# A change to a kernel

A Trainium2 kernel in raw Bass. Each change is traced through the code before it is run; then its result is given, and at the end why.

## The inputs

From the reference program:

~~~python
D_MODEL = 1024
BATCH = 1
SEQ = 256
DEPTH = 2
CONV_DIM = 512
CONV_WIDTH = 3
NSA_HEADS = 8
NSA_GROUPS = 2
HEADS_PER_GROUP = NSA_HEADS // NSA_GROUPS
HEAD_DIM = 64
ROT_DIM = HEAD_DIM // 4
ROPE_THETA = 500000.0
CMP_BLOCK = 32
CMP_STRIDE = 16
CMP_HIDDEN = 256
SLC_BLOCK = 64
N_SELECT = 16
WINDOW = 512
MEM_LEN = 256
MEM_HEADS = 4
MEM_HEAD_DIM = 128
D_FF = 2816
Q_BLOCK = 128
EPS = 1e-6
NEG = -1e30
BIG = 1e30
SPLIT_SIZES = (CONV_DIM, CONV_DIM, CONV_DIM, NSA_HEADS * HEAD_DIM, 6 * NSA_GROUPS * HEAD_DIM, 3 * NSA_HEADS, MEM_HEADS * MEM_HEAD_DIM, 3 * D_MODEL)
MIX_IN = 3 * CONV_DIM + NSA_HEADS * HEAD_DIM + 6 * NSA_GROUPS * HEAD_DIM + 3 * NSA_HEADS + MEM_HEADS * MEM_HEAD_DIM + 3 * D_MODEL
RMS_EPS = 1e-6
SSD_HEAD_DIM = 64
SSD_D_INNER = D_MODEL
SSD_HEADS = SSD_D_INNER // SSD_HEAD_DIM
SSD_GROUPS = 4
SSD_D_STATE = 128
SSD_CONV = 4
SSD_CHUNK = 256
SSD_CONV_DIM = SSD_D_INNER + 2 * SSD_GROUPS * SSD_D_STATE
DIL_HEAD_DIM = 64
DIL_HEADS_PER_GROUP = 8
def setup_inputs(seed=0):
    out = dict(first_inputs(seed))
    for name, value in second_inputs(seed + 1).items():
        if name != "x":
            out[name + "_2"] = value
    return out
def setup_inputs(seed=0):
    import zlib
    import numpy as np
    out = dict(_drawn_inputs(seed))
    spreads = {}
    factors = {'mem_norm': 6.194,
     'cmp_pos_k': 8.0,
     'cmp_k_b1': 31.362,
     'cmp_v_b1': 8.0,
     'even_conv_b_2': 8.0,
     'even_ssd_norm_w_2': 2.826,
     'even_q_norm_2': 8.0,
     'even_k_norm_2': 8.0,
     'odd_norm_w_2': 8.0,
     'odd_q_norm_2': 8.0,
     'odd_k_norm_2': 8.0}
    for name, (base, spread) in spreads.items():
        noise = np.random.default_rng([zlib.crc32(name.encode()), seed]).standard_normal(out[name].shape)
        drawn = base * np.exp(spread * noise) if base else spread * noise
        out[name] = jnp.asarray(drawn.astype(out[name].dtype))
    for name, factor in factors.items():
        out[name] = (out[name] * factor).astype(out[name].dtype)
    return out
~~~

## The kernel

This version passes the check below. Parts that the changes do not touch are left out, as marked.

~~~python
from contextlib import ExitStack
import concourse.bass as bass
import numpy as np
from concourse import mybir
F32 = mybir.dt.float32
F32R = mybir.dt.float32r
I32 = mybir.dt.int32
ALU = mybir.AluOpType
ACT = mybir.ActivationFunctionType
AX = mybir.AxisListType
P = 128
SEQ, NT = 256, 2
D, KD = 1024, 8
# ... lines 14 to 103 left out
    for kind, first, n in (("gate", U_GATE, N_GATE), ("branch", U_BRANCH, N_BRANCH)):
# ... lines 105 to 116 left out
    kind, at = place(u)
# ... lines 118 to 128 left out
def occupants(units, used, before):
# ... lines 130 to 132 left out
    for u in units:
# ... lines 134 to 136 left out
        free_at.append(max(last[place(u)] + 1, 1 - HIGHS))
# ... lines 138 to 150 left out
EVEN_UNITS = [("dil", h, 0) for h in range(8)]
ODD_UNITS = [("moba", p, 0) for p in range(MOBA_H // 2)]
Y_STEPS = (7, 8, 10, 12)
LAG = {"mix": 2, "dil": 2, "moba": 1}
SCORE_BUFFERS = 3
BRANCHES = {"nsa": 2, "mem": 1, "dil": 3, "moba": 2}
# ... lines 157 to 161 left out
class Jobs:
# ... lines 163 to 180 left out
    def attention(self, tag, units):
        lag, outputs = LAG[tag], 0
        for s in range(len(units) + lag + 1):
            if s < len(units):
                for b in range(BRANCHES[units[s][0]]):
# ... lines 186 to 189 left out
            if 0 <= s - lag < len(units):
                for b in range(BRANCHES[units[s - lag][0]]):
                    self.add("T", "PT", tag, s - lag, b)
            if s > lag and units[s - lag - 1][2] == 0:
                if tag == "mix":
                    self.put(4 + outputs % 2, "PV", tag, s - lag - 1)
                else:
                    self.add("Y", "PV", tag, s - lag - 1)
# ... lines 198 to 216 left out
    for kind, at in MIX_TILES:
        j.add("G", kind, at)
    for kind, at in ROPED:
# ... lines 220 to 236 left out
def tail_jobs():
# ... lines 238 to 249 left out
    for n in range(12):
        j.add("T", "qkT", "dil", n)
# ... lines 252 to 262 left out
    j.attention("dil", EVEN_UNITS)
# ... lines 264 to 272 left out
    for s in range(MOBA_H // 2):
        for b in range(2):
            j.add("G", "S", "moba", s, b)
            j.add("T", "PT", "moba", s, b)
        j.put(4 + s % 2, "og", s)
        j.put(6 + s % 2, "PV", "moba", s)
# ... lines 279 to 283 left out
CONST = {
    "ident": P, "inv": 1, "causal": 384, "dil0": 384, "dil1": 384, "dil2": 384, "reach": 384,
    "cmp_add": 2 * NCMP, "cmp_one": 2 * NCMP, "upto": P, "ones": P, "rotate": P,
    "cos2": 2 * ROT, "sin2": 2 * ROT, "pair": 2 * NCMP,
# ... lines 288 to 303 left out
def build(nc, weights, par, par2, const, posts, x_in, mem_in, pos_in, out):
    ctx = ExitStack()
    with ctx:
# ... lines 307 to 315 left out
        full = [sem(f"full{b}") for b in range(8)]
        free = [sem(f"free{b}") for b in range(8)]
        lay = [0]
        class Job:
            def __init__(self, *name, plus=0):
                part = FRONT if name in FRONT.number else LAYER if name in LAYER.number else TAIL
                self.at, n = part.number[name]
                self.bank = psum[:, self.at, :]
                layers_done = DEPTH if part is TAIL else lay[0]
                before = 0 if part is FRONT else layers_done * LAYER.count[self.at] + FRONT.count[self.at]
                self.round = before + n + plus
                self.full, self.free = full[self.at], free[self.at]
            def wait_empty(self, eng):
                eng.wait_ge(self.free, self.round + 1)
            def wait_full(self, eng):
                eng.wait_ge(self.full, self.round + 1)
            def wait_emptied(self, eng):
                eng.wait_ge(self.free, self.round + 2)
# ... lines 334 to 377 left out
            ks = slice(4 * half, 4 * half + 4)
            eng.tensor_tensor(hL[:, i, ks, :], h_whole[:, i, ks, :], hH[:, i, ks, :].bitcast(F32), ALU.subtract)\
                .then_inc(nL_ready[i], 1)
        def two_names(name, shape):
            with nc.sbuf_tensor(name, shape, F32) as plain:
                pass
            return plain, sb(name + "_r", shape, F32R)
        ring, ring_r = two_names("ring", [P, SLOTS, CHUNK])
        cst_at, n_const = columns(CONST)
        par_at, n_par = columns(PARAM)
        par2_at, n_par2 = columns(PARAM2)
        cst = sb("cst", [P, n_const])
        pars = sb("pars", [P, DEPTH * n_par])
        pl = sb("pl", [P, n_par])
        p2 = sb("p2", [P, n_par2])
        def C(name):
            return cst[:, cst_at[name][0]:cst_at[name][1]]
        def A(name):
            return pl[:, par_at[name][0]:par_at[name][1]]
        def A2(name):
            return p2[:, par2_at[name][0]:par2_at[name][1]]
        ident = C("ident")
        x = sb("x", [P, NT, D])
        low_high, low_high_r = two_names("xs", [P, 2 * NT, D])
        xs, xs_r = low_high[:, 0:NT, :], low_high_r[:, 0:NT, :]
        hH_buffer = low_high_r[:, NT:2 * NT, :].rearrange("p i n -> p (i n)")
        gpost, gpost_r = two_names("gpost", [P, 2, D])
        small = sb("small", [P, 96])
        eps, eps4 = small[:, 0:1], small[:, 1:2]
        ss, std, rstd = small[:, 2:4], small[:, 4:6], small[:, 6:8]
        pss, pstd, prstd = small[:, 8:10], small[:, 10:12], small[:, 12:14]
        pss2 = small[:, 53:55]
        mx3 = small[:, 16:28].rearrange("p (u n) -> p u n", u=2)
        nmx = small[:, 28:36].rearrange("p (u n) -> p u n", u=2)
        sm = small[:, 36:44].rearrange("p (u n) -> p u n", u=2)
        rs = small[:, 44:52].rearrange("p (u n) -> p u n", u=2)
        act, act_r = two_names("act", [P, 2, 2, SEQ])
        sil, gT = act[:, 0], act[:, 1]
        Sb = sb("Sb", [P, 2, 3 * 384])
        PTs, PTs_r = two_names("PTs", [P, 2, 3 * 384])
# ... lines 418 to 423 stand in the diff
            def __init__(self, ap, size):
                self.ap, self.size, self.at = ap, size, 0
            def take(self, *shape):
                n = int(np.prod(shape))
                a, self.at = self.at, self.at + n
                assert self.at <= self.size, self.at
                names = "abcd"[:len(shape)]
                return self.ap[:, a:a + n].rearrange(
                    f"p ({' '.join(names)}) -> p {' '.join(names)}", **dict(zip(names, shape)))
        r1 = Space(region[:, :], REGION)
        sg = r1.take(KD * 3, SEQ)
        memT = r1.take(KD, SEQ)
        cos_angle, sin_angle = r1.take(SEQ), r1.take(SEQ)
        at_y = r1.at
        yconvT, ynsaT, ymemT = r1.take(CF, SEQ), r1.take(4, SEQ), r1.take(4, SEQ)
        hmT = region[:, r1.at - 8 * SEQ:r1.at].rearrange("p (k t) -> p k t", k=KD)
        at_q = r1.at
        ropes = r1.take(2, 6, SEQ)
        rope_in, rope_out = ropes[:, 0], ropes[:, 1]
        mergedT = ropes.rearrange("p a b t -> p (a b) t")[:, 0:KD, :]
        hk, hv = r1.take(2, 2 * NCMP), r1.take(2, 2, 4, 32)
        kcT, vc = r1.take(2, NCMP), r1.take(2, HD)
        vtok, gate = r1.take(NT, 2 * P), r1.take(NT, 24)
        at_mk = r1.at
        mkT, mv = r1.take(4, SEQ), r1.take(NT, 512)
        at_g = r1.at
        qmT = r1.take(4, SEQ)
        cs, cstat = r1.take(NT, NHEAD, NCMP), r1.take(4, NT * NHEAD)
        Pc, PcT = r1.take(NT, NHEAD, 32), r1.take(2, SEQ)
        at_h = r1.at
        mt = PcT
        s1 = Space(Sflat, 2304)
        usb, cu, cacc = s1.take(2, SEQ), s1.take(2, SEQ + 2), s1.take(2, SEQ)
        cosT, sinT = s1.take(SEQ), s1.take(SEQ)
        s2 = Space(PTflat, 2304)
        rt = s2.take(2, 2, SEQ)
        flat = s2.take(2, 16, 2, NCMP)
        r2 = Space(region[:, :], REGION)
        first_highs = r2.take(12, SEQ)
# ... lines 463 to 471 left out
        Z = gpost
# ... lines 473 to 598 left out
        def unit_base(tag):
            return {"mix": lay[0] * len(MIX_UNITS), "dil": DEPTH * len(MIX_UNITS),
                    "moba": DEPTH * len(MIX_UNITS) + len(EVEN_UNITS)}[tag]
        def prob_tiles(kind, s, b):
# ... lines 603 to 605 left out
            elif kind == "dil":
# ... lines 607 to 610 left out
        def scores_of(kind, s):
            n = s % SCORE_BUFFERS
            if kind == "dil":
                return (Sb[:, 0], Sb[:, 1], xs[:, :, :].rearrange("p i n -> p (i n)")[:, 0:1152])[n]
            return Sflat[:, n * 768:(n + 1) * 768]
        def out_half(unit):
            kind, h, g = unit
            if kind == "mem":
                return slice(0, P)
            if kind in ("moba", "nsa"):
                return slice(0, P)
            half = h % 2
            return slice(half * HD, (half + 1) * HD)
        def probs_of(kind, s):
            if kind == "mem":
                return [((0, SEQ), 0), ((SEQ, 2 * SEQ), 1)]
            if kind == "dil":
                return [((0, 384), 0), ((384, 1152), 1)]
            return [(r, 2 * b + i) for b in range(BRANCHES[kind])
# ... lines 630 to 657 left out
        def _(pool):
# ... lines 659 to 666 left out
            def body():
                for j, slot in enumerate((0, 1, 0)):
# ... lines 669 to 673 left out
                    pool.dma_start(gpost[:, slot, :], posts[3 * lay[0] + j].partition_broadcast(P))\
# ... lines 675 to 677 left out
        def _(pe):
            lay[0] = 0
            used = []
            def mm(bank, lhsT, rhs, start, stop, signal=None):
                ins = pe.matmul(bank, lhsT, rhs, start=start, stop=stop)
                if signal is not None:
                    ins.then_inc(signal, 1)
                elif used:
                    ins.then_inc(used.pop(0), 1)
            def turn(bank, tile, signal=None):
# ... lines 688 to 690 left out
                elif used:
# ... lines 692 to 711 left out
            def feature_tile(job, w, rhs, k=KD):
                job.wait_empty(pe)
                for kk in range(k):
                    mm(job.bank[:, 0:SEQ], w[:, kk * P:(kk + 1) * P], rhs[:, kk, :],
# ... lines 716 to 719 left out
            def products(out, lhs, rhs, start, stop, signal=None):
                pairs = ((0, 0), (0, 1), (1, 0))
                for n, (a, b) in enumerate(pairs):
                    mm(out, lhs[a], rhs[b], start and n == 0, stop and n == 2, signal if n == 2 else None)
            def four_rows(job, i, k, first, unit_at, done=lambda kk: None, between=None):
# ... lines 725 to 730 left out
                for kk in fours:
# ... lines 732 to 734 left out
                    mm(job.bank, hH[:, i, kk, :], weights(unit.high, kk), kk == 0, False)
                pe.wait_ge(nL_ready[i], 2 * (k - 1) + first // 4 + 1)
                for kk in fours:
                    mm(job.bank, hL[:, i, kk, :], weights(Split(unit_at(kk // 2)).high, kk), False, False)
                if between is not None:
                    between()
                for kk in fours:
# ... lines 742 to 744 left out
                    mm(job.bank, hH[:, i, kk, :], weights(unit.low, kk), False, kk == KD - 1,
                       job.full if kk == KD - 1 else None)
                    done(kk)
            def split_tile(job, half, u, signal, it=0):
# ... lines 749 to 751 left out
                for kk in range(KD):
                    w = unit.high[:, kk * P:(kk + 1) * P]
                    mm(to, w, hH[:, :, kk, :], kk == 0, False)
                    mm(to, w, hL[:, :, kk, :], False, False)
                pe.wait_ge(l_ready, unit.count)
                for kk in range(KD):
                    mm(to, unit.low[:, kk * P:(kk + 1) * P], hH[:, :, kk, :], False, kk == KD - 1,
                       signal if kk == KD - 1 else None)
            def wide_tile(job, u, signal, it=0):
# ... lines 761 to 763 left out
                for kk in range(KD):
                    mm(to, unit.high[:, kk * P:(kk + 1) * P], h_both[:, :, kk, :], kk == 0, False)
                pe.wait_ge(l_ready, unit.count)
                for kk in range(KD):
                    mm(to[:, NT:2 * NT, :], unit.low[:, kk * P:(kk + 1) * P], hH[:, :, kk, :], False, kk == KD - 1,
                       signal if kk == KD - 1 else None)
            def split_feature(job, u):
                job.wait_empty(pe)
                split_tile(job, 0, u, job.full)
                used.append(h_room)
            def ffn(f, k):
                at = U_FFN2 if f else U_FFN1
                if f == 0:
                    pe.wait_ge(hm_ready, 2 * NT + lay[0])
                    w = chunk(AT_KEYS)
                    for h in range(3):
                        if h == 1 and lay[0]:
                            norm(("ffn", f), k, [0])
                        elif h == 2:
                            norm(("ffn", f), k, [1] if lay[0] else range(NT))
                        feature_tile(Job("mk", h), w[:, h * MTILE:], hmT)
                    used.append(w_used[AT_KEYS % SLOTS])
# ... lines 786 to 793 left out
                def up_value(t, it=0):
# ... lines 795 to 797 left out
                    used.append(h_room)
# ... lines 799 to 816 left out
                def rows(i, first, between=None):
                    def done(kk):
                        if i and kk % 2:
                            used.append(h_room)
                        if i and kk == 5:
                            used.append(w_used[at // 3 % SLOTS])
# ... lines 823 to 890 left out
            def attention(tag, units, q_of, k_of, v_of, extra=None, before=None):
                base = unit_base(tag)
                def pair_scores(s):
# ... lines 894 to 896 left out
                    for n in range(NT):
                        for b, job in enumerate(jobs):
                            mm(job.bank[:, n * P:P + n * SEQ], q_of(s, b)[:, n * P:(n + 1) * P],
                               k_of(s, b)[:, 0:(n + 1) * P], True, True, job.full if n else None)
                def scores(s, branches):
# ... lines 902 to 906 left out
                    if kind == "dil" and 0 in branches:
# ... lines 908 to 910 left out
                        for n in range(NT):
                            for b, job in enumerate(jobs):
# ... lines 913 to 915 left out
                                mm(to, q_of(s, b)[:, n, :], k_of(s, b) if n else k_of(s, b)[:, 0, :], True, True,
                                   job.full if n else None)
                        return
                    for b in branches:
# ... lines 920 to 922 left out
                        if kind == "mem":
                            for i in range(NT):
                                mm(job.bank[:, i * SEQ:(i + 1) * SEQ], q[:, i * P:(i + 1) * P], k,
                                   True, True, job.full if i else None)
                        else:
                            mm(job.bank[:, 0:P], q[:, 0, :], k[:, 0, :], True, True)
                            mm(job.bank[:, P:3 * P].rearrange("p (i t) -> p i t", i=NT), q[:, 1, :], k, True, True, job.full)
                def turns(s, branches):
                    pe.wait_ge(p_ready, base + s + 1)
                    for b in branches:
                        job = Job("PT", tag, s, b)
                        job.wait_empty(pe)
                        tiles = prob_tiles(units[s][0], s, b)
                        for n, tile in enumerate(tiles):
                            turn(job.bank[:, n * P:(n + 1) * P], tile, job.full if n == len(tiles) - 1 else None)
                def pair_outputs(s):
                    job = Job("PV", tag, s)
                    job.wait_empty(pe)
                    for b in range(2):
                        Job("PT", tag, s, b).wait_emptied(pe)
                        rows = job.bank[b * HD:(b + 1) * HD, :]
                        pt = PTs[:, s % 2, b * 384:(b + 1) * 384]
                        v0, v1 = v_of(s, b)
                        mm(rows[:, 0:SEQ], v0, pt[:, 0:SEQ], True, False)
                        mm(rows[:, P:SEQ], v1, pt[:, SEQ:3 * P], False, True, job.full if b else None)
                def branch_outputs(s):
                    _, a, branch = units[s]
                    job = Job("PV", tag, output_of(units, s))
                    if branch == 0:
                        job.wait_empty(pe)
                    todo = []
                    for g in range(2):
                        Job("PT", tag, s, g).wait_emptied(pe)
                    for n in range(NT):
                        for g in range(2):
                            pt = PTs[:, s % 2, g * 384:(g + 1) * 384]
                            rows = job.bank[g * HD:(g + 1) * HD, :]
                            todo.append((rows[:, n * P:SEQ], v_of(s, g)[n], pt[:, n * SEQ:SEQ + n * P], branch == n == 0))
                    if branch:
                        for g in range(2):
                            some = slice(32 * a, 32 * a + 32)
                            todo.append((job.bank[g * HD:(g + 1) * HD, 0:SEQ], vc[some, g, :], PcT[some, g, :], False))
                    for n, (o, v, p, first) in enumerate(todo):
# ... lines 966 to 971 stand in the diff
                        pair_outputs(s)
                        return
                    if kind == "nsa":
                        branch_outputs(s)
                        return
                    job = Job("PV", tag, s)
                    job.wait_empty(pe)
                    todo = []
                    half = out_half(units[s])
                    for b in range(BRANCHES[kind]):
                        Job("PT", tag, s, b).wait_emptied(pe)
                        pt = PTs[:, s % 2, b * 384:]
                        if kind == "mem":
                            pt = PTs[:, s % 2, :]
                            for n in range(NT):
                                todo.append((job.bank[:, 0:SEQ], v_of(s, b)[n], pt[:, n * SEQ:(n + 1) * SEQ]))
                        else:
                            v0, v1 = v_of(s, b)
                            todo.append((job.bank[half, 0:SEQ], v0, pt[:, 0:SEQ]))
                            todo.append((job.bank[half, P:SEQ], v1, pt[:, SEQ:3 * P]))
                    for n, (o, v, p) in enumerate(todo):
                        mm(o, v, p, n == 0, n == len(todo) - 1, job.full if n == len(todo) - 1 else None)
                lag = LAG[tag]
                for s in range(len(units) + lag + 1):
                    if before is not None:
                        before(s)
                    for some in (range(0, 2), range(2, 3)):
                        if s < len(units):
                            scores(s, [b for b in some if b < BRANCHES[units[s][0]]])
                        if extra is not None and some.start == 0:
# ... lines 1002 to 1008 stand in the diff
                feature_tile(Job("mk", 3), w, hmT)
                jobs = [Job("mv", i) for i in range(NT)]
                for kk in range(KD):
                    if kk == 4:
                        used.append(w_used[AT_C % SLOTS])
                        norm("mix", k)
                        w = chunk(AT_C + 1)
                    at = (MTILE if kk < 4 else 0) + kk % 4 * 512
                    for i, job in enumerate(jobs):
                        if kk == 0:
                            job.wait_empty(pe)
                        mm(job.bank, hmT[:, kk, i * P:(i + 1) * P], w[:, at:at + 512],
                           kk == 0, kk == KD - 1, job.full if kk == KD - 1 else None)
                used.append(w_used[(AT_C + 1) % SLOTS])
                normed("mix")
                pe.wait_ge(const_in, 16)
                pe.wait_ge(par_in, 16)
                parted(k - 1)
                turn_next = []
                def rotated():
                    if turn_next:
                        kind, at = turn_next.pop(0)
                        Job(kind, at).wait_emptied(pe)
                        job = Job("rot", kind, at)
                        job.wait_empty(pe)
                        pe.matmul(job.bank[:, 0:SEQ], C("rotate"), rope_in[:, ROPED.index((kind, at)), :],
                                  start=True, stop=True).then_inc(job.full, 1)
                for n, (kind, at) in enumerate(MIX_TILES):
                    split_feature(Job(kind, at), U_A + n)
                    if n % 3 == 2:
                        used.append(w_used[(AT_A + n // 3) % SLOTS])
                    rotated()
                    if (kind, at) in ROPED:
                        turn_next.append((kind, at))
                pe.wait_ge(l_ready, Split(U_B + N_B - 1).count)
                ws = [H_ring[:, U_B % HIGHS * UNIT:(U_B % HIGHS + N_B) * UNIT], ring_r[:, AT_B % SLOTS, :]]
                for i in range(NT):
                    job = Job("tok", i)
                    job.wait_empty(pe)
# ... lines 1048 to 1052 left out
                def gate_tile(n):
                    m, b = divmod(n, 3)
                    split_feature(Job("gate", m, b), U_GATE + n)
                    if b == 2:
                        used.append(w_used[(AT_GATE + m) % SLOTS])
                    if n in (3 * GATE_CHUNKS - 3, 3 * GATE_CHUNKS - 2):
                        empty = AT_EMPTY + n - (3 * GATE_CHUNKS - 3)
                        chunk(empty)
                        used.append(w_used[empty % SLOTS])
                def hidden_turned(c):
# ... lines 1063 to 1065 left out
                    for m in range(2):
                        mm(job.bank[:, m * P:m * P + 2 * NCMP], usb[0:4 * NCMP, c, m * P:(m + 1) * P],
                           C("pair")[0:4 * NCMP, :], True, True, job.full if m else None)
                for c in range(2):
# ... lines 1070 to 1072 left out
                    for n in range(4):
                        u = CMP_UNITS[4 * c + n]
                        unit = Split(u)
                        for part, (ready, w) in enumerate(((h_ready, unit.high), (l_ready, unit.low))):
                            pe.wait_ge(ready, unit.count)
                            for j in range(4):
                                first, last = n == part == j == 0, n == j == 3 and part
                                mm(job.bank[0:4 * NCMP, 0:256],
                                   flat_parts[:, c, 4 * n + j].rearrange("p h n -> p (h n)"),
                                   w[:, j * 256:(j + 1) * 256], first, bool(last), job.full if last else None)
                        used.append(h_room)
                        if u % 3 == 2 or u == CMP_UNITS[-1]:
                            used.append(w_used[u // 3 % SLOTS])
# ... lines 1086 to 1091 left out
                for g in range(2):
                    for m in range(2):
                        mm(job.bank[g * HD:(g + 1) * HD, 0:NCMP], A("w2k")[:, m * HD:(m + 1) * HD],
                           hk[:, m, g * NCMP:(g + 1) * NCMP], m == 0, m == 1)
                Job("hidT", 1).wait_emptied(pe)
                for g in range(2):
                    for m in range(2):
                        mm(job.bank[:, (g + 1) * HD:(g + 2) * HD], hv[:, m, g].rearrange("p j n -> p (j n)"),
# ... lines 1100 to 1102 left out
                for i in range(NT):
                    job = Job("cmp_S", i)
                    job.wait_empty(pe)
                    for a in range(4):
                        at = a * 2 * NCMP
                        mm(job.bank[:, at:at + 2 * NCMP], rope_in[:, a, i * P:(i + 1) * P],
# ... lines 1109 to 1131 left out
                def v_of(s, g):
                    kind, a, branch = MIX_UNITS[s]
                    if kind == "mem":
                        return [mv[:, n, a * P:(a + 1) * P] for n in range(NT)]
                    at = branch * P + g * HD
                    return [vtok[:, n, at:at + HD] for n in range(NT)]
# ... lines 1138 to 1140 left out
                attention("mix", MIX_UNITS, q_of, k_of, v_of, gates)
                for m in range(KD):
                    for b in range(3):
# ... lines 1144 to 1155 left out
                        if n % 2:
                            used.append(h_room)
                        if n % 6 == 5:
                            used.append(w_used[(AT_BRANCH + n // 6) % SLOTS])
# ... lines 1160 to 1168 left out
            def project_rows(name, first, k, parts, before, i, some, by_half=False):
                jobs = [Job(name, 2 * i + half) for half in range(2)]
                for n, half in [(n, half) for half in range(2) for n in some] if by_half else \
# ... lines 1172 to 1181 left out
                    if i and half:
                        used.append(h_room)
                        if n % 3 == 2 or n == k - 1:
                            used.append(w_used[(first + n) // 3 % SLOTS])
# ... lines 1186 to 1200 left out
            def unit_used(u, last):
                used.append(h_room)
                if u % 3 == 2 or u == last:
                    used.append(w_used[u // 3 % SLOTS])
# ... lines 1205 to 1227 left out
            def even_tile(kind, t):
                u = even_unit(kind, t)
                split_feature(Job(kind, t), u)
                if u % 3 == 2 or u == last_even:
                    used.append(w_used[u // 3 % SLOTS])
# ... lines 1233 to 1269 left out
            def state_products(some):
                for g in some:
# ... lines 1272 to 1274 left out
                    mm(job.bank[:, 0:SEQ], b_[:, 0:P], c_, True, True)
                    mm(job.bank[:, SEQ:3 * P], b_[:, P:SEQ], c_[:, P:SEQ], True, True, job.full)
# ... lines 1277 to 1281 left out
            even_block(7, lambda j: heads_turned("dil", Q_TURNS[j], 12))
            even_block(9)
            even_block(10, lambda j: heads_turned("dil", K_TURNS[j], 12))
# ... lines 1285 to 1288 left out
            mm(job.bank[:, 0:SSD_H], C("upto"), a[:, 0, :], True, True)
            mm(job.bank[:, SSD_H:2 * SSD_H], C("ones"), a[:, 0, :], True, False)
            mm(job.bank[:, SSD_H:2 * SSD_H], C("upto"), a[:, 1, :], False, True, job.full)
# ... lines 1292 to 1314 left out
            for n in range(9):
                if n < 8:
                    job = Job("decay", n)
                    job.wait_empty(pe)
                    for hh in range(2):
                        h = 2 * n + hh
                        mm(job.bank[:, hh * SEQ:(hh + 1) * SEQ], ident[0:SSD_H, h:h + 1].broadcast_to([SSD_H, P]),
# ... lines 1322 to 1326 left out
                if n >= 1:
                    pe.wait_ge(decay_done, n)
                    for hh in range(2):
# ... lines 1330 to 1336 left out
                        mm(j0.bank[:, cols], e[:, 0:P], xdt[:, 0, h * HD:(h + 1) * HD], True, True,
                           j0.full if last else None)
                        mm(j1.bank[:, cols], e[:, P:2 * P], xdt[:, 0, h * HD:(h + 1) * HD], True, False)
                        mm(j1.bank[:, cols], e[:, 2 * P:3 * P], xdt[:, 1, h * HD:(h + 1) * HD], False, True,
                           j1.full if last else None)
            all_emptied(pe, [("qkT", "dil", n) for n in range(12)])
            def head_tile(qk, tile, half):
                return QK[half * HD:(half + 1) * HD, qk, :, tile * P:(tile + 1) * P]
            attention("dil", EVEN_UNITS,
# ... lines 1346 to 1391 left out
            def out_gates(s):
                if s <= last:
                    split_feature(Job("og", s), U_OA + s)
                    if s % 3 == 2 or s == last:
                        used.append(w_used[(AT_OA + s // 3) % SLOTS])
            def first_rows(s):
# ... lines 1398 to 1400 left out
                elif s == last + 2:
# ... lines 1402 to 1411 left out
        def _(act_):
# ... lines 1413 to 1416 left out
            def norm(k, source=x, after=None, tiles=range(NT)):
                for i in tiles:
# ... lines 1419 to 1421 left out
                    elif source is x:
# ... lines 1423 to 1439 left out
            def post_step(step, i, n, left, right, share):
# ... lines 1441 to 1443 left out
                elif step == 1:
# ... lines 1445 to 1509 left out
                    split(U_EVEN, 0, AHEAD)
                post(("ffn_out", f), 0.5, [0])
                if final:
                    split(U_EVEN, AHEAD, AHEAD_N)
                else:
                    split(next_unit(), 0, 1)
                norm(k + 1, tiles=[0])
                scale_first(lay[0] + 1)
                if final:
                    act_.wait_ge(par2_in, 16)
                    post(("ffn_out", f), 0.5, [1], steps=(0,))
                    norm_parts("even", [0], [0])
                    post(("ffn_out", f), 0.5, [1], steps=(1,))
                    norm_parts("even", [0], [1])
                post(("ffn_out", f), 0.5, [1], steps=(2,) if final else (0, 1, 2))
                if final:
                    split(U_EVEN, AHEAD_N, HIGHS - 1)
                else:
                    split(next_unit(), 1, AHEAD)
                norm(k + 1, tiles=[1])
            def copy(job, dst, src, func=ACT.Copy, **kw):
                job.wait_full(act_)
                act_.activation(dst, src, func, **kw).then_inc(job.free, 1)
            def memory_keys(h):
                job = Job("mk", h)
                copy(job, mkT[:, h, :], job.bank[:, 0:SEQ])
            def attention(tag, units, extra=None):
                base = unit_base(tag)
                def exps(s):
                    kind = units[s][0]
                    act_.wait_ge(mx_ready, base + s + 1)
                    scale = SCALE_MEM if kind == "mem" else SCALE
                    todo = probs_of(kind, s)
                    for n, ((a, b), c) in enumerate(todo):
                        p = scores_of(kind, s)[:, a:b]
                        ins = act_.activation(p, p, ACT.Exp, bias=nmx[:, s % 2, c:c + 1],
                                              scale=scale, accum_out=sm[:, s % 2, c:c + 1])
                        if n == len(todo) - 1:
                            ins.then_inc(exp_done, 1)
                def evacuate(s, branches):
                    kind = units[s][0]
                    for b in branches:
                        job = Job("PT", tag, s, b)
                        if b == 0 and s >= 2:
                            before, a, branch = units[s - 2]
                            if before == "nsa" and branch == 0:
                                act_.wait_ge(slc_read, 4 * lay[0] + a + 1)
# ... lines 1557 to 1563 stand in the diff
                    if n == 3:
                        evacuate(turned, range(0, 2))
                    if s < len(units):
                        exps(s)
                    if extra is not None:
                        extra(s)
                    evacuate(turned, range(2 if n == 3 else 0, n))
            def mixer(k):
                for i in range(NT):
                    norm(k, tiles=[i])
                memory_keys(3)
                norm_parts("mix")
                for u in AB_UNITS[:HIGHS]:
                    high_part(act_, u)
                act_.wait_ge(trig_in, 1)
                own(act_.activation(sinT, sin_angle, ACT.Sin))
                act_.activation(cosT, cos_angle, ACT.Sin).then_inc(trig_done, 1)
                for i in range(NT):
                    job = Job("mv", i)
                    copy(job, mv[:, i, :], job.bank)
                for n, (kind, at) in enumerate(MIX_TILES):
                    if 1 <= n < len(AB_UNITS) - HIGHS + 1:
                        high_part(act_, AB_UNITS[n + HIGHS - 1])
                    if n >= len(MIX_TILES) - 2:
                        for u in CMP_UNITS[2 * (n - len(MIX_TILES) + 2):][:2]:
                            high_part(act_, u)
                    job = Job(kind, at)
                    if kind == "u":
                        copy(job, usb[:, at % 2, :], job.bank[:, 0:SEQ])
                    elif (kind, at) in ROPED:
                        copy(job, rope_in[:, ROPED.index((kind, at)), :], job.bank[:, 0:SEQ])
                    elif kind == "qm":
                        copy(job, qmT[:, at, :], job.bank[:, 0:SEQ])
                for i in range(NT):
                    for u in CMP_UNITS[4:6] if i == 0 else CMP_UNITS[6:7]:
                        high_part(act_, u)
                    job = Job("tok", i)
                    job.wait_full(act_)
                    own(act_.activation(vtok[:, i, :], job.bank[:, 0:2 * P], ACT.Copy))
                    copy(job, gate[:, i, :], job.bank[:, 2 * P:2 * P + 24], ACT.Sigmoid)
                high_part(act_, CMP_UNITS[7])
                Job("cg", CF - 1).wait_emptied(act_)
                for c in range(2):
                    job = Job("hid", c)
                    copy(job, usb[0:4 * NCMP, c, :], job.bank[0:4 * NCMP, 0:256])
# ... lines 1609 to 1636 left out
                copy(job, vc, job.bank[:, HD:3 * HD].rearrange("p (g d) -> p g d", g=2))
                def gate_copy(n):
                    job = Job("gate", *divmod(n, 3))
                    copy(job, sg[:, n, :], job.bank[:, 0:SEQ], ACT.Tanh, scale=0.5)
# ... lines 1641 to 1651 left out
                def gates(s):
# ... lines 1653 to 1656 left out
                    if s == 1:
                        job = Job("cmp_PT")
                        copy(job, PcT, job.bank.rearrange("p (g t) -> p g t", g=2))
# ... lines 1660 to 1663 left out
                def branch_high(g):
                    a, b = Y_GROUPS[g]
                    if g == 0:
                        Job("PV", "mix", 3).wait_full(act_)
                        Job("bg", 3).wait_emptied(act_)
                    elif g == 1:
                        all_emptied(act_, [("PV", "mix", u) for u in range(4)])
                    else:
                        Job("PV", "mix", 4 + 2 * (g - 2)).wait_emptied(act_)
# ... lines 1673 to 1707 left out
            for i in range(NT):
                for half in range(2):
                    act_.wait_ge(hm_ready, NT * i + half + 1)
                    copy(Job("norm", "mem", i, half), memT[:, 4 * half:4 * half + 4, i * P:(i + 1) * P],
# ... lines 1712 to 1734 left out
            def tiles_convolved(some):
                for t in some:
                    highs_to(EVEN_AT["xbc", t] + HIGHS)
                    job = Job("xbc", t)
                    copy(job, xp[:, t % 2, 3:3 + SEQ], job.bank[:, 0:SEQ])
                    if t >= 1:
                        convolved(t - 1)
            def block_copied(c, turned=((), (), (), ()), root_at=None):
                for j in range(4):
# ... lines 1744 to 1746 left out
                    for n in turned[j]:
                        qk, f = divmod(2 * n, 12)
                        job = Job("qkT", "dil", n)
                        copy(job, QK[:, qk, :, f * P:(f + 2) * P].rearrange("p i (t c) -> p t i c", t=2),
                             job.bank.rearrange("p (t i c) -> p t i c", t=2, i=NT), scale=A2(("qs_dil", "ks_dil")[qk]))
                for i in range(NT):
                    job = Job("eb", c, i)
                    if c < 6:
                        copy(job, QK[:, c // 3, i, c % 3 * 512:(c % 3 + 1) * 512], job.bank)
                    elif c < 9:
                        copy(job, V[:, i, (c - 6) * 512:(c - 5) * 512], job.bank)
                    else:
                        copy(job, Z[:, i, (c - 9) * 512:(c - 8) * 512], job.bank)
# ... lines 1760 to 1771 left out
            for i in range(NT):
                job = Job("dt", i)
                copy(job, dt3[:, 0, i, :], job.bank[:, 0:SSD_H])
            block_copied(3, root_at=2)
            for n in range(4):
                i, half = n // 2, n % 2
                job = Job("xs", n)
                copy(job, xtok[:, i, half * 512:(half + 1) * 512], job.bank)
# ... lines 1780 to 1790 left out
            copy(job, dts[:, 2, :], job.bank[:, 0:2 * SSD_H])
            job = Job("acsT")
            copy(job, acsT[0:SSD_H, :], job.bank[0:SSD_H, 0:SEQ])
            for n in range(8):
                highs_to(EVEN_AT["eg", 0] + n + HIGHS)
                if n < 4:
                    job = Job("eg", n)
                    copy(job, egT[:, n, :], job.bank[:, 0:SEQ])
                elif n == 6:
# ... lines 1800 to 1807 left out
            def mixed_high(kk):
                for head in (2 * (kk - 8), 2 * (kk - 8) + 1):
                    Job("PV", "dil", head).wait_emptied(act_)
                act_.activation(evenH[:, kk, :], even_mixedT[:, kk, :], ACT.Copy).then_inc(eH_ready, 1)
            def even_highs_made(s):
                if s == 0:
                    for i in range(NT):
                        job = Job("eb", 8, i)
                        copy(job, V[:, i, 2 * 512:3 * 512], job.bank)
# ... lines 1817 to 1827 left out
            attention("dil", EVEN_UNITS, even_highs_made)
# ... lines 1829 to 1846 left out
            for c in range(6):
                split(U_OB, HIGHS if c == 0 else 4 * c + 4, min(4 * c + 8, N_OB + 4))
                for i in range(NT):
                    job = Job("ob", c, i)
                    dst = QK[:, c // 2, i] if c < 4 else V[:, i, :]
                    copy(job, dst[:, c % 2 * 512:(c % 2 + 1) * 512], job.bank)
                if c in (2, 4):
                    qk_root(2, c // 4, MOBA_H)
                if c >= 4:
                    for n in range(4 * (c - 4), 4 * (c - 4) + 4):
                        job = Job("qkT", "moba", n)
                        copy(job, odd_qkT[:, 2 * n:2 * n + 2, :], job.bank.rearrange("p (t s) -> p t s", t=2),
                             scale=A2(("qs_moba", "ks_moba")[n // 4]))
            odd_out_at = {4: (0,), 5: (1, 2), 6: (3, 4), 7: (5, 6), 8: (7,)}
            def mixed_high(p):
                Job("PV", "moba", p).wait_emptied(act_)
# ... lines 1863 to 1878 left out
        def _(dve):
# ... lines 1880 to 1929 left out
            def post_step(step, i, n, slot, left, right):
                if step == 0:
                    right.wait_full(dve)
                    dve.tensor_tensor(xs[:, i, 512:D], right.bank, gpost[:, slot, 512:D], ALU.mult).then_inc(post_right, 1)
                elif step == 1:
                    left.wait_full(dve)
                    dve.wait_ge(post_left, n)
                    dve.tensor_tensor(xs[:, i, 0:512], left.bank, gpost[:, slot, 0:512], ALU.mult).then_inc(left.free, 1)
# ... lines 1938 to 2012 left out
            def attention(tag, units, evacuate, extra=None, gate_low=lambda n: None):
                base = unit_base(tag)
                def front(s):
# ... lines 2016 to 2018 left out
                    if s >= n:
                        Job("PT", tag, s - n, BRANCHES[units[s - n][0]] - 1).wait_full(dve)
                    for b in range(BRANCHES[kind]):
# ... lines 2022 to 2028 left out
                        mask = C(f"dil{b}") if kind == "dil" else C("causal")
                        if kind == "dil":
                            to, at = [(b * P, P), (384 + b * SEQ, SEQ)], (b, 3 + b)
                        else:
                            to, at = [(b * 384, P), (b * 384 + P, SEQ)], (2 * b, 2 * b + 1)
                        for i, ((o, n), c) in enumerate(zip(to, at)):
                            src = i * P
                            ins = dve.tensor_tensor_reduce(S_[:, o:o + n], job.bank[:, src:src + n], mask[:, src:src + n],
                                                           1.0, NEG, ALU.add, ALU.max, m[:, c:c + 1])
                            if i:
                                ins.then_inc(job.free, 1)
                            else:
                                own(ins)
                    job.wait_emptied(dve)
                    if kind == "dil":
                        own(dve.tensor_reduce(m[:, 0:2], m[:, 0:6].rearrange("p (i b) -> p i b", i=NT), AX.X, ALU.max))
                        own.settle()
                    n = len(probs_of(kind, s))
                    dve.tensor_scalar(nmx[:, s % 2, 0:n], m[:, 0:n], -(SCALE_MEM if kind == "mem" else SCALE), None,
                                      ALU.mult).then_inc(mx_ready, 1)
                def back(s):
                    kind, a, branch = units[s]
                    dve.wait_ge(exp_done, base + s + 1)
                    todo = probs_of(kind, s)
                    r = rs[:, s % 2, 0:len(todo)]
                    own(dve.reciprocal(r, sm[:, s % 2, 0:len(todo)]))
                    own.settle()
                    if kind == "nsa":
                        w = gate.rearrange("p i (g h) -> p g i h", g=2)[:, :, :, 3 * a + 1 + branch]
                        own(dve.tensor_tensor(r.rearrange("p (g i) -> p g i", g=2), r.rearrange("p (g i) -> p g i", g=2),
                                              w, ALU.mult))
                        own.settle()
                    for n, ((u, v), c) in enumerate(todo):
                        p = scores_of(kind, s)[:, u:v]
                        if kind == "moba":
                            ins = dve.tensor_scalar(p, p, r[:, c:c + 1], 0.5, ALU.mult, ALU.mult)
                        else:
                            ins = dve.tensor_scalar(p, p, r[:, c:c + 1], None, ALU.mult)
                        if n == len(todo) - 1:
                            ins.then_inc(p_ready, 1)
                def collect(s):
                    if units[s][0] == "nsa" and units[s][2] == 0:
                        return
# ... lines 2072 to 2078 stand in the diff
                        front(s)
                        gate_low(EARLY_GATES + 2 + 2 * s)
                    if 1 <= s <= len(units):
                        back(s - 1)
                    if extra is not None:
                        extra(s)
                    if s >= behind:
                        collect(s - behind)
            def mixer(k, p):
                for i in range(NT):
                    scaled(i, k)
                norm("mix", k, A("gm"))
                dve.wait_ge(const_in, 16)
                for u in AB_UNITS[:HIGHS]:
                    low_part(dve, u)
                dve.wait_ge(trig_done, lay[0] + 1)
                own(dve.memset(cu[:, :, 0:2], 0.0))
                pending = []
                def rotated():
                    if not pending:
                        return
                    kind, at = pending.pop(0)
                    r = ROPED.index((kind, at))
                    job = Job("rot", kind, at)
                    Job(kind, at).wait_emptied(dve)
                    own(dve.tensor_tensor(rt[:, r % 2, 0, :], rope_in[:, r, :], cosT, ALU.mult))
                    job.wait_full(dve)
                    dve.tensor_tensor(rt[:, r % 2, 1, :], job.bank[:, 0:SEQ], sinT, ALU.mult).then_inc(job.free, 1)
                    own.settle()
                    job.wait_emptied(dve)
                    dve.tensor_tensor(rope_out[:, r, :], rt[:, r % 2, 0, :], rt[:, r % 2, 1, :], ALU.add)\
                        .then_inc(rope_ready, 1)
                for n, (kind, at) in enumerate(MIX_TILES):
                    if 1 <= n < len(AB_UNITS) - HIGHS + 1:
                        low_part(dve, AB_UNITS[n + HIGHS - 1])
                    if n >= len(MIX_TILES) - 2:
                        for u in CMP_UNITS[2 * (n - len(MIX_TILES) + 2):][:2]:
                            low_part(dve, u)
                    job = Job(kind, at)
                    if kind == "cg":
# ... lines 2119 to 2129 left out
                    elif kind == "bg":
# ... lines 2131 to 2134 left out
                    elif kind in ("kc", "vc"):
# ... lines 2136 to 2152 left out
                    elif kind == "qm" and at < 2:
# ... lines 2154 to 2162 left out
                    if (kind, at) in ROPED:
                        pending.append((kind, at))
# ... lines 2165 to 2169 left out
                one = C("cmp_one").rearrange("p (i n) -> p i n", i=NT)
# ... lines 2171 to 2188 left out
                for i in range(NT):
                    own(dve.tensor_tensor(cs[:, i], cs[:, i], bc(one[:, i], 1, NHEAD), ALU.mult))
# ... lines 2191 to 2548 left out
            def y_steps(s):
                if s == 0:
                    scanned(1)
                elif s in (1, 2):
# ... lines 2553 to 2556 left out
                elif s in (3, 4):
                    own.settle()
                    own(dve.tensor_tensor(yt[:, s - 3], ysb[:, s - 3], ysb[:, s - 3], ALU.mult))
                elif s == 5:
# ... lines 2561 to 2563 left out
                elif s == 9:
                    dve.wait_ge(y_std, 1)
                    own(dve.reciprocal(stat[:, 2, 0:8], stat[:, 1, 0:8]))
                elif s == 10:
# ... lines 2568 to 2571 left out
                elif s == 10:
                    mixed_low(8)
                    low_part(dve, U_EO + 6)
                elif s == 11:
                    mixed_low(9)
            attention("dil", EVEN_UNITS, even_out, y_steps)
# ... lines 2578 to 2603 left out
            for head in (6, 7):
                Job("PV", "dil", head).wait_emptied(dve)
# ... lines 2606 to 2669 left out
def constants():
# ... lines 2671 to 2687 left out
    c["pair"] = np.concatenate([np.eye(2 * NCMP)] * 2 + [np.zeros((P - 4 * NCMP, 2 * NCMP))])
# ... lines 2689 to 2717 left out
def layer_chunks(v, l):
# ... lines 2719 to 2747 left out
    units = []
# ... lines 2749 to 2755 left out
    rows += [[mtile(w_, t * P) for t in pair for w_ in branch] for pair in groups(list(range(KD)), 2)]
# ... lines 2757 to 2760 left out
def tail_chunks(v):
# ... lines 2762 to 2765 left out
    k0, v0, g0 = q0 + 1536, q0 + 3072, q0 + 4608
    starts = [b + c * 512 for b in (q0, k0, v0) for c in range(3)] + [0, 512]
# ... lines 2768 to 2838 left out
~~~

## The check

Each version is built for the chip and then run in the instruction-level simulator with its race detector on. The run must end, and the outputs must be finite and agree with the reference within bounds. A version can fail by a data race, a semaphore race, a deadlock, NaN or inf, wrong values, a read of memory that it has not written, or a refusal by the build. The simulator fills memory that was never written with NaN and refuses most reads of bytes that still belong to an earlier tile. The race detector takes semaphore waits and drains, with what follows from them, as order. Queue order serves between TensorE's matmuls and transposes, except in the row-tile case below; on another engine it does not order a compute instruction's write after an earlier compute instruction's read, whatever the distance. It also counts as data races, when nothing orders them, two engines on one PSUM bank and 32-partition quadrant, reads included; two matmuls from different row tiles of one tiling mode into one bank and quadrant; and two Pool instructions in which different Q7 cores both read or both write the same 16 partitions, the cores being counted from each operand's start partition. A wait on an engine's compute instruction covers its earlier compute instructions. Most reads of SBUF or PSUM bytes last written under another tensor's name are refused, padding included.

## Change 1, to the kernel above

~~~diff
--- before.py
+++ after.py
@@ -418,6 +418,7 @@
         Sflat = Sb[:, :, :].rearrange("p u n -> p (u n)")
         PTflat = PTs[:, :, :].rearrange("p u n -> p (u n)")
         junk = Sflat[:, 0:D]
+        dil_turned = [PTs[:, 0, :], PTs[:, 1, :], gpost[:, :, :].rearrange("p s n -> p (s n)")[:, 0:3 * 384]]
         REGION = 22700
         region, region_r = two_names("region", [P, REGION])
         class Space:
@@ -966,6 +967,19 @@
                         last = n == len(todo) - 1
                         mm(o, v, p, first, bool(branch) and n >= len(todo) - 2,
                            (job.full if branch else slc_read) if last else None)
+                def head_outputs(pair):
+                    todo = []
+                    for s in pair:
+                        job, half = Job("PV", tag, s), out_half(units[s])
+                        job.wait_empty(pe)
+                        for b in range(BRANCHES["dil"]):
+                            Job("PT", tag, s, b).wait_emptied(pe)
+                            pt = dil_turned[s % 3][:, b * 384:(b + 1) * 384]
+                            v0, v1 = v_of(s, b)
+                            todo.append((2 * b, job, job.bank[half, 0:SEQ], v0, pt[:, 0:SEQ]))
+                            todo.append((2 * b + 1, job, job.bank[half, P:SEQ], v1, pt[:, SEQ:3 * P]))
+                    for n, job, o, v, p in sorted(todo, key=lambda one: one[0]):
+                        mm(o, v, p, n == 0, n == 5, job.full if n == 5 else None)
                 def outputs(s):
                     kind = units[s][0]
                     if kind == "moba":
@@ -1002,7 +1016,9 @@
                             extra(s)
                         if 0 <= s - lag < len(units):
                             turns(s - lag, [b for b in some if b < BRANCHES[units[s - lag][0]]])
-                    if s > lag:
+                    if tag == "dil" and s > lag and (s - lag) % 2 == 0:
+                        head_outputs((s - lag - 2, s - lag - 1))
+                    elif tag != "dil" and s > lag:
                         outputs(s - lag - 1)
             def mixer(k):
                 w = chunk(AT_C)
@@ -1557,7 +1573,7 @@
                             else:
                                 Job("PV", tag, output_of(units, s - 2)).wait_full(act_)
                         n = 512 if kind == "mem" else 384
-                        copy(job, PTs[:, s % 2, b * 384:b * 384 + n], job.bank[:, 0:n])
+                        copy(job, (dil_turned[s % 3] if kind == "dil" else PTs[:, s % 2, :])[:, b * 384:b * 384 + n], job.bank[:, 0:n])
                 for s in range(len(units) + LAG[tag]):
                     turned = s - LAG[tag]
                     n = BRANCHES[units[turned][0]] if turned >= 0 else 0
@@ -2072,7 +2088,7 @@
                     job = Job("PV", tag, output_of(units, s))
                     job.wait_full(dve)
                     evacuate(units[s], job, out_half(units[s]))
-                behind = LAG[tag] + 2
+                behind = LAG[tag] + (3 if tag == "dil" else 2)
                 for s in range(len(units) + behind):
                     if s < len(units):
                         gate_low(EARLY_GATES + 1 + 2 * s)
~~~

### Trace

1. The hunks in order.
 - Hunk 1 adds `dil_turned`: `PTs[:, 0, :]`, `PTs[:, 1, :]` and the first 1152 columns of `gpost`.
 - Hunk 2 adds `head_outputs(pair)`. It issues the PV matmuls of two heads together, reading `dil_turned[s % 3]` and writing two PV jobs.
 - Hunk 3 calls it for "dil" when `s - lag` is positive and even; other tags keep `outputs`.
 - Hunk 4 makes ScalarE's `evacuate` write `dil_turned[s % 3]` for dil.
 - Hunk 5 moves VectorE's `behind` for dil from 4 to 5.

2. Shapes. `PTs[:, u, :]` is 1152 wide. The third entry is 1152 of gpost's 2048 fp32 columns per partition. Slices of 384 for b = 0, 1, 2 end at 1152. ScalarE writes SBUF and TensorE reads SBUF, so the operands are legal. `gpost`, not `gpost_r`, is both written and read, so the name matches.

3. Who else holds those bytes? `Z = gpost`, and `copy(job, Z[:, i, (c - 9) * 512:(c - 8) * 512], job.bank)` fills it earlier. The slice covers `Z[:, 0]` and 128 columns of `Z[:, 1]`. Could a late read of Z race with the write for unit 2?
 - The y steps run on VectorE. Steps 3 and 4 already square `ysb`, which points to the gating at steps 1 and 2, whose lines are left out.
 - ScalarE writes unit 2 after PT(2, 0) is full. TensorE's `turns(2)` waits `p_ready` at base + 3, raised by `back(2)` in VectorE trip 3, after `extra(1)` and `extra(2)`.
 - Reads of Z made up to step 2 are therefore ordered. Any later read stands in unprinted lines.

4. PV trips. `LAG["dil"]` is 2 and there are 8 units, so TensorE's s runs 0 to 10. Pairs are (0,1) at s=4, (2,3) at s=6, (4,5) at s=8 and (6,7) at s=10. All heads are covered once.

5. Matmul order. Per head there are 3 branches × 2, with keys 0 to 5. The stable sort alternates the two heads. Key 0 starts over columns 0:256 of the head's half, and key 5 raises `job.full`. Do the two open groups clear each other's bits? The Trainium skill's PSUM page says a starting matmul clears a bank over the quadrants it writes. Even and odd heads use partitions 0-63 and 64-127, so the quadrants differ even in one bank. This closes.

6. Reuse of the three buffers. Unit 3 overwrites buffer 0, read by unit 0. `Job("PV", tag, output_of(units, s - 2)).wait_full(act_)` waits for PV 1, issued after PV 0's last matmul. The Trainium skill's TensorE page says matmuls complete in program order, so the buffer is free. Unit 4 waits for PV 2, later than unit 1's reads. No race arises here.

7. That same wait needs a deadlock test. It was not changed: unit s still waits for PV(s−2), although buffer s%3 was last used by unit s−3. Where is PV 0 now issued? At TensorE s=4 the order is
 - `scores(4, [0,1])`, `turns(2, [0,1])`,
 - `scores(4, [2])`, `turns(2, [2])`,
 - `head_outputs((0, 1))`.
 Before the change PV 0 came at s=3, ahead of all of `turns(2)`. Now it stands behind them.

8. ScalarE in trip 4: `turned` = 2, n = 3, so `evacuate(2, range(0, 2))` runs first. At b=0, s=2 ≥ 2, the unit before is dil, so ScalarE stops until PV 0 is full. No T bank holding unit 2 is released before that.

9. Can TensorE pass `turns(2, [2])` without such a release? Each PT job does `job.wait_empty(pe)` on its T bank. Three turned tiles must be held at once, so T needs at least three banks. With two, PT(2, 2) takes the bank of PT(2, 0), which ScalarE frees only after PV 0, and PV 0 is issued only after PT(2, 2): a closed cycle.

10. How many T banks are there? The line defining them is left out. Printed lines bound it.
 - The moba plan adds S to "G" and PT to "T" while putting "og" on `4 + s % 2` and PV on `6 + s % 2`. Banks 4 to 7 are taken there, which points to G and T sharing banks 0 to 3.
 - Scores write two jobs side by side (`for b, job in enumerate(jobs)`), so G has at least two.
 - The split `(range(0, 2), range(2, 3))` on TensorE, and ScalarE's evacuation of 0 and 1 before `exps(s)` and of 2 afterwards, suits rings of two.
 Two T banks is thus the likely reading, though not a printed fact.

11. The old order with two T banks, as a consistency test. At s=4 the old TensorE had already issued PV 0 at s=3, whose inputs PT(0, ·) were evacuated in ScalarE trip 2. ScalarE could free PT(2, 0) and PT(2, 2) followed. The old code runs with two banks, so its passing does not require three.

12. If T had three or more banks: TensorE passes `turns(2)`, `head_outputs` needs PT(1, ·) emptied, done in ScalarE trip 3, and PV 0 releases ScalarE. At s=6 the same pattern repeats with PV 2.

13. PV banks. `head_outputs` waits for both PV jobs to be empty before any matmul, so ring "Y" needs two banks. Its size is left out; the name and four scan banks suggest several. For pair (2, 3), VectorE's `collect(0)` comes at s=5 and `collect(1)` at s=6, after `back(5)`. `back(5)` needs ScalarE's `exps(5)`, which comes before ScalarE's wait for PV 2 in trip 6. No cycle arises there with two banks.

14. `behind` = 5: VectorE's s runs 0 to 12, collecting head 0 at s=5 and head 7 at s=12. `y_steps(12)` is now also called; its lines are left out, but the printed chain tests s by value.

15. Weighing. Sums, buffer reuse and bits close. The unchanged PV(s−2) wait, for unit 2 now met only after that unit's third turn, closes a cycle on every schedule when the T ring has two banks, which the printed bank numbers favour. Next come an unseen late read of Z and a T ring of three. The forecast is a deadlock at unit 2 of the dil attention.

Verdict before the run: it deadlocks (chance of passing: 37 in 100).

### Result

The version deadlocked.

~~~text
DeadlockException: Deadlock detected!
simulate(): machine quiescent with 11 timeline(s) still parked — deadlock:
  Core 0: PE waits for ACT, ACT waits for PE.
  The program has branches, so an instruction said to be still to come may never run.
  Core 0: PE is stuck at I-8247 (Matmult, kernel.py:689): free2 (Sem110) is 109 and must be >= 110. ACT I-11999 (Activation, kernel.py:1548) would add 1, but comes 1 instruction after I-11998, where ACT is stuck; 24 more instructions would add to it.
  Core 0: ACT is stuck at I-11998 (EventSemaphore, just before kernel.py:1548): full4 (Sem104) is 22 and must be >= 23. PE I-8268 (Matmult, kernel.py:683) would add 1, but comes 17 instructions after I-8247, where PE is stuck; 10 more instructions would add to it.
  Core 0: DVE is stuck at I-15602 (EventSemaphore, just before kernel.py:2044): full2 (Sem102) is 109 and must be >= 110. PE I-8249 (Matmult, kernel.py:689) would add 1, but comes 2 instructions after I-8247, where PE is stuck; 23 more instructions would add to it.
  Core 0: PL is stuck at I-16175 (EventSemaphore, just after kernel.py:675): barrier_Pool_Activation_PE_DVE_SP_gather (Sem96) is 0 and must be >= 4. SP I-16172 (Drain, just after kernel.py:656) would add 1, but comes 12 instructions after I-16179, where SP is stuck; 3 more instructions woul
~~~

## Trying a fix

Step 9 found this. PE's `free2` wait for 110 is PT(2, 2) needing PT(2, 0) released; ACT's `full4` wait for 23 is PV 0, issued later. Dil needs the owner of buffer `s % 3`, unit s - 3, awaited instead; DVE merely follows. The PL line is cut.

~~~diff
--- before.py
+++ after.py
@@ -1567,10 +1567,11 @@
                     for b in branches:
                         job = Job("PT", tag, s, b)
-                        if b == 0 and s >= 2:
-                            before, a, branch = units[s - 2]
+                        old = s - (3 if kind == "dil" else 2)
+                        if b == 0 and old >= 0:
+                            before, a, branch = units[old]
                             if before == "nsa" and branch == 0:
                                 act_.wait_ge(slc_read, 4 * lay[0] + a + 1)
                             else:
-                                Job("PV", tag, output_of(units, s - 2)).wait_full(act_)
+                                Job("PV", tag, output_of(units, old)).wait_full(act_)
                         n = 512 if kind == "mem" else 384
                         copy(job, (dil_turned[s % 3] if kind == "dil" else PTs[:, s % 2, :])[:, b * 384:b * 384 + n], job.bank[:, 0:n])
~~~

Unit 2 now starts without a PV wait, and units 3 to 7 wait for PV 0 to 4, each issued by TensorE before that unit's turns. Each wait still covers the last reads of the buffer overwritten. Risks lie in left-out lines: a late read of Z under unit 2, a Y ring whose order the paired outputs disturb, or a ScalarE step that expects the earlier collection. A pass is more likely than not. Chance of passing: 71 in 100.

The patched version passed the check.

The run confirms that the wait moved to unit s - 3 breaks the cycle, in the simulator only, since the patched version was not run on a chip. The patch cures the fault and gives up neither the paired heads nor the third buffer. Naming PT(2, 0) and PT(2, 2) leaned on a left-out bank list. The risks over Z, the Y ring and later ScalarE steps were guesses about left-out lines, and none showed.

## Why change 1 failed

The rule, from the debugging-hangs page of the Trainium skill, is that a semaphore wait hangs when its increment cannot come: here it stands behind an instruction that needs a release from beyond the wait. In the kernel before the change, PV 0 was issued at s = 3, ahead of `turns(2)`, which protected the same wait. A chip would hang too (not run).

The trace in hindsight. Steps 7 to 9 decided it, and they hold.

Step 10 rested on a left-out bank line, "the likely reading, though not a printed fact". The result fits it.

Step 13 left the size of the Y ring open, and the pass shows only that the ring suffices. Step 3's late read of Z was left open; the patched version still turns unit 2 into `gpost` and draws no race report. Step 14's unseen `y_steps(12)` also stays in the patched version, which passed.

To carry over. When matmuls are moved later to be issued in pairs, recheck every wait on their completion that stands before a release their own queue needs first. When a buffer ring grows from two to three, its reuse wait needs to cover only the last reader of the buffer overwritten, now three units back; a wait left on a later unit is no race, but can close a cycle.
